# A change to a kernel

A Trainium2 kernel in raw Bass. Each change is traced through the code before it is run; then its result is given, and at the end why.

## The inputs

From the reference program:

~~~python
D_MODEL = 1024
BATCH = 1
SEQ = 512
DEPTH = 2
GRID_W = 64
CTX_LEN = 256
NORM_EPS = 1e-6
NA_HEADS = 8
NA_HEAD_DIM = 64
NA_WIDTH = NA_HEADS * NA_HEAD_DIM
NA_MAX_ROWS = 8
NA_COLS = 16
HY_WIDTH = D_MODEL - NA_WIDTH
HY_ORDER = 2
HY_SHORT = 3
HY_EMB = 33
HY_BANDS = (HY_EMB - 1) // 2
HY_FFN = 64
HY_MIN_DECAY = math.log(1e-2) / 1.5
HY_MAX_DECAY = math.log(1e-2) / 0.3
EVEN_IN = 3 * NA_WIDTH + (HY_ORDER + 1) * HY_WIDTH
RW_HEAD = 64
RW_HEADS = D_MODEL // RW_HEAD
RW_DECAY_LORA = 64
RW_AAA_LORA = 64
RW_GATE_LORA = 160
RW_GN_EPS = 64e-5
FFN_HIDDEN = -(-8 * D_MODEL // (3 * 256)) * 256
N_EVEN = (DEPTH + 1) // 2
N_ODD = DEPTH // 2
kernel_name = 'hybrid_natten_hyena_rwkv7_dit'
~~~

The reference program's inputs, by name, type and shape:

~~~text
x: float32 [1, 512, 1024]
c: float32 [1, 1024]
ctx: float32 [1, 256, 1024]
c_ctx: float32 [1024]
mod_w: float32 [2, 1024, 6144]
mod_b: float32 [2, 6144]
norm_g: float32 [2, 4, 1024]
ffn_w1: float32 [2, 1024, 2816]
ffn_w3: float32 [2, 1024, 2816]
ffn_w2: float32 [2, 2816, 1024]
mix_w_in: float32 [1, 1024, 3072]
mix_w_out: float32 [1, 1024, 1024]
na_rpb: float32 [1, 8, 15, 31]
hy_short_w: float32 [1, 3, 1536]
hy_short_b: float32 [1, 1536]
hy_pos_w1: float32 [1, 33, 64]
hy_pos_b1: float32 [1, 64]
hy_pos_w2: float32 [1, 64, 64]
hy_pos_b2: float32 [1, 64]
hy_pos_w3: float32 [1, 64, 2048]
hy_sin_freq: float32 [1, 64]
hy_skip: float32 [1, 2, 512]
rw_mu: float32 [1, 6, 1024]
rw_w_rkv: float32 [1, 3, 1024, 1024]
rw_w_o: float32 [1, 1024, 1024]
rw_w0: float32 [1, 2, 1024]
rw_w1: float32 [1, 2, 1024, 64]
rw_w2: float32 [1, 2, 64, 1024]
rw_a0: float32 [1, 2, 1024]
rw_a1: float32 [1, 2, 1024, 64]
rw_a2: float32 [1, 2, 64, 1024]
rw_g1: float32 [1, 1024, 160]
rw_g2: float32 [1, 160, 1024]
rw_k_k: float32 [1, 1024]
rw_k_a: float32 [1, 1024]
rw_r_k: float32 [1, 2, 16, 64]
rw_ln_w: float32 [1, 1024]
rw_ln_b: float32 [1, 1024]
~~~

## The kernel

This version passes the check below. Parts that the changes do not touch are left out, as marked.

~~~python
import concourse.bass as bass
from concourse import mybir
from contextlib import ExitStack
import numpy as np
import math
F32 = mybir.dt.float32
F32R = mybir.dt.float32r
ALU = mybir.AluOpType
ACT = mybir.ActivationFunctionType
AX_X = mybir.AxisListType.X
D = 1024
L = 512
C = 256
T = L + C
CT = D // 128
F = 2816
FT = F // 128
HALF = T // 2
GRID = 64
ROWS = L // GRID
WIN = 16
NH = 8
HW = 512
# ... lines 24 to 27 left out
CH = 64
# ... lines 29 to 36 left out
def shape_constants():
    f4 = np.float32
    t = {}
    i = np.arange(128)
# ... lines 41 to 55 stand in the diff
        t[f"dft{n}"] = np.ascontiguousarray(
            m.reshape(4, n // 128, 128, n).transpose(2, 0, 1, 3)).astype(f4)
    bands = (EMB - 1) // 2
    feats, cols = [], []
    for n in (L, C):
        pos = np.arange(n, dtype=f4)
        tt = np.linspace(0.0, 1.0, n, dtype=f4)
        ang = f4(2.0 * math.pi / n) * pos[:, None] * np.linspace(1e-4, bands - 1, bands, dtype=f4)[None, :]
        feats.append(np.concatenate([tt[:, None], np.cos(ang), -np.sin(ang)], -1).T)
# ... lines 65 to 87 left out
def hybrid_dit_kernel(nc, a, out):
    ctx = ExitStack()
    with ctx:
        def sb(name, shape, dt=F32):
            return ctx.enter_context(nc.sbuf_tensor(name, shape, dt))
        def sem(name):
            return ctx.enter_context(nc.semaphore(name))
        PS = ctx.enter_context(nc.psum_tensor("PS", [128, 8, 512], F32))
        NROWS = (80, 96, 104, 80)
        PBASE = (0, 80, 176, 280)
        with ExitStack() as places:
            _, HR, YR, _, WRR, TMPR = (places.enter_context(nc.sbuf_tensor(name, shape, F32R)) for name, shape in (
# ... lines 100 to 105 left out
        X = sb("X", [128, CT, T])
        Hraw = sb("Hraw", [128, CT * HP])
        H = Hraw[:, 0:CT * T].rearrange("p (c t) -> p c t", c=CT)
        Hpad = Hraw[:, :].rearrange("p (c t) -> p c t", c=CT)
        Y = sb("Y", [128, CT, T])
        Yf = Y[:, :, :].rearrange("p c t -> p (c t)")
        P = sb("P", [128, 24, T])
        Pf = P[:, :, :].rearrange("p c t -> p (c t)")
        WR = sb("WR", [128, SLOTS, SLOT_K, 128])
        WRf = WR[:, :, :, :].rearrange("p s k m -> p (s k m)")
        TMPN = 9624
        TMP = sb("TMP", [128, TMPN])
        ident = sb("ident", [128, 128])
        ones = sb("ones", [128, 128])
        PC = sb("PC", [128, sum(NROWS)])
        modT = sb("modT", [128, 2, 48, 2])
# ... lines 122 to 128 stand in the diff
                views.append(base[:, at:at + n])
                at += n
            assert at <= base.shape[1], (at, base.shape)
# ... lines 132 to 137 stand in the diff
        def halves(bank, n=T):
            if n == T:
                return PS[:, bank:bank + 2, 0:HALF]
            return PS[:, bank, 0:n]
        def as_halves(ap, n=T):
            return ap.rearrange("p (h t) -> p h t", h=2) if n == T else ap
        def segs(n=T):
            return ((0, L, 0), (L, T, 1)) if n == T else ((0, L, 0),)
        passed = sem("passed")
# ... lines 147 to 152 left out
        mod_mm = sem("mod_mm")
        mod_row = sem("mod_row")
        mod_cols = sem("mod_cols")
        mod_added = sem("mod_added")
# ... lines 157 to 171 left out
        SQ, ROOT, SCL, GATE, _ = carve(TMP, [2 * T, T, 2 * T, 2 * T, 0])
        SQ = SQ.rearrange("p (s t) -> p s t", s=2)
        SCL = SCL.rearrange("p (s t) -> p s t", s=2)
        GATE = GATE.rearrange("p (s t) -> p s t", s=2)
# ... lines 176 to 185 left out
        def dense_load(sp, d, first=False):
# ... lines 187 to 204 left out
        H_R = HR[:, 0:CT * T].rearrange("p (c t) -> p c t", c=CT)
        WH = TMPR[:, 7 * T:7 * T + SLOTS * 1024].rearrange("p (s k m) -> p s k m", s=SLOTS, m=128)
        weights_hi = sem("weights_hi")
        weights_split = sem("weights_split")
# ... lines 209 to 253 left out
        def dense_evict_act(act, d):
            if d.kind != "gate":
                act.sem_inc(d.unit_free, d.units)
            with act.Fori(0, d.groups) as i:
                for u in range(d.units):
                    last_slot = u if d.kind == "plain" else (2 * u if d.kind == "gate" else 2 * u + 1)
                    bank = 2 * u if d.kind == "plain" else 4 * u
# ... lines 261 to 264 left out
                    else:
                        act.wait_ge(consts_in, CONST_DMAS)
                        dst = d.dest[:, bass.ds(d.units * i + u, 1), 0:d.n].rearrange("p a t -> p (a t)")
                        nc.scalar.activation(as_halves(dst, d.n), halves(bank, d.n), ACT.Copy)\
                          .then_inc(d.unit_free, 1)
        def gate_evict_dve(v, d, silu_base):
            v.sem_inc(d.unit_free, d.units)
            with v.Fori(0, d.groups) as i:
                for u in range(2):
                    v.wait_ge(slots_used, 4 * d.base + 4 * i + 2 * u + 2)
                    v.wait_ge(silu_ready, silu_base + 2 * i + u + 1)
                    dst = d.dest[:, bass.ds(2 * i + u, 1), 0:d.n].rearrange("p a t -> p (a t)")
# ... lines 277 to 296 left out
        def norm_scale_dve(v, q, src, n, residual=None, split=None, gains=0, between=None):
# ... lines 298 to 308 left out
            for t in range(CT):
                if residual is None and t >= 2:
                    v.wait_ge(normed, NORMED_BASE[q] + t - 1)
                ins = nc.vector.tensor_tensor(as_halves(SCL[:, t % 2, 0:n], n), as_halves(src(t), n),
                                              halves(2, n), ALU.mult)
                ins.then_inc(scaled, 1)
# ... lines 315 to 326 left out
        def norm_shift_act(act, q, n, l, k, dest, split=None):
            def upper(t):
                hi, raw, _, before = split
                act.wait_ge(normed, NORMED_BASE[q] + t + 1)
                nc.scalar.activation(hi(t), raw(t), ACT.Copy).then_inc(input_hi, 1)
            for t in range(CT):
# ... lines 333 to 335 left out
                for s0, s1, w in segs(n):
                    j = (0 if k == 0 else 24) + t
                    last = nc.scalar.activation(dest(t, s0, s1), SCL[:, t % 2, s0:s1], ACT.Identity,
                                                bias=modT[:, l, j, w:w + 1], scale=DER[:, l, k, w, t:t + 1])
# ... lines 340 to 343 left out
        class Chain:
            def __init__(self, eng, s, per=0):
                self.eng, self.s, self.per, self.k, self.turn = eng, s, per, 0, 0
            def start(self, i):
                assert i is None or self.k in (0, self.per), (self.k, self.per)
                self.turn, self.k = i * self.per, 0
            def link(self, ins):
                self.k += 1
                ins.then_inc(self.s, 1)
# ... lines 353 to 582 stand in the diff
        HPM, ZT, T4, DEC = carve(HYA, [2 * 4 * HW, 4 * HW, 4 * HW, 2 * HW])
        HPM = HPM.rearrange("p (a k w) -> p a k w", a=2, k=4)
        YRI = HPM
# ... lines 586 to 588 left out
        DF, HIDT, DELTA, TIMES, PW1, PW2, PM, RN = carve(TMP, [8192, T, HW, 12, HID, HID, 4, 8])
        PW3, AB = carve(Yf, [4 * HW, 8 * HW])
        AB = AB.rearrange("p (a k w) -> p a k w", a=2, k=4)
# ... lines 592 to 615 left out
        z_mm = sem("z_mm")
        zmul_done = sem("zmul_done")
        y_ready = sem("y_ready")
# ... lines 619 to 625 stand in the diff
                             (PM[0:HID, 1:2], a["hy_pos_b2"].rearrange("a n -> n a")),
                             (PM[0:HID, 2:3], a["hy_sin_freq"].rearrange("a n -> n a"))):
                sp.dma_start(dst, src).then_inc(hy_in, 16)
            sp.dma_start(dft(L), a["dft512"]).then_inc(dft_in, 16)
            sp.wait_ge(conv3_done, 12)
            sp.dma_start(FEATS[0:EMB, :], a["feats"]).then_inc(feats_in, 16)
            sp.wait_ge(conv_mm, 8)
            sp.dma_start(dft(C), a["dft256"]).then_inc(dft_in, 16)
# ... lines 634 to 658 left out
        def mlp_act(act):
            for k, dst in enumerate((HIDP, HIDT)):
                act.wait_ge(mlp_arg, k + 1)
                nc.scalar.activation(dst[0:HID, :], ARG[0:HID, :], ACT.Sin).then_inc(mlp_hid, 1)
# ... lines 663 to 794 left out
        NMOD = 6
# ... lines 796 to 798 left out
        MOD_SUM, MOD_TURN = 6, 7
# ... lines 800 to 851 left out
        def mod_cols_dve(v, g):
# ... lines 853 to 856 left out
            dst = modT[:, l, 16 * part:16 * part + 16, :].rearrange("p (j q) w -> p q j w", j=4)
            src = PS[:, MOD_TURN, :].rearrange("p (q j r) -> p q j r", q=4, j=4)[:, :, :, 0:2]
# ... lines 859 to 867 left out
        def inputs_dve(v):
            nc.vector.memset(CS[:, :, :], 0.0).then_inc(c_silu, 1)
            nc.vector.memset(small[:, 0:1], EPS).then_inc(consts_set, 1)
            nc.vector.memset(small[:, 1:2], -1.0).then_inc(consts_set, 1)
            nc.vector.memset(small[:, 3:4], GN_EPS).then_inc(consts_set, 1)
            v.wait_ge(params_in, 16)
        IN_TILES = 24
        IN_UNITS = 3
        def late_chunks(t):
            return range(len(LATE) * t // IN_TILES, len(LATE) * (t + 1) // IN_TILES)
        def inproj_sp(sp):
            for t in range(IN_TILES):
                if t >= SLOTS:
                    sp.wait_ge(slots_used, t - SLOTS + 1)
                sp.dma_start(WR[:, t % SLOTS, 0:CT, :], inproj.w[t]).then_inc(w_full[t % SLOTS], 16)
# ... lines 883 to 888 left out
        def inproj_pe(pe):
            for t in range(IN_TILES):
                u = t % IN_UNITS
                if t >= IN_UNITS:
                    pe.wait_ge(inproj.unit_free, t - IN_UNITS + 1)
                pe.wait_ge(weights_split, t + 1)
                for k in range(CT):
# ... lines 896 to 898 left out
                    for p, (w, x) in enumerate(((w_hi, inproj.rhs(k)), (w_hi, inproj.lo(k)), (w_lo, inproj.rhs(k)))):
                        for b in range(2):
                            last = nc.tensor.matmul(PS[:, 2 * u + b, 0:HALF], w, x[:, HALF * b:HALF * b + HALF],
# ... lines 902 to 907 left out
            mod_turn_pe(pe, NMOD - 1)
        def inproj_act(act):
# ... lines 910 to 917 stand in the diff
        consts_set = sem("consts_set")
        def output_pe(pe, updates):
# ... lines 920 to 928 left out
        def output_act(act):
            for k in range(4):
                for h in range(2):
                    act.wait_ge(out_T, 2 * k + h + 1)
                    nc.scalar.activation(Yf[:, 1024 * k + 512 * h:1024 * k + 512 * h + 512],
                                         PS[:, 2 * (k % 3) + 2 + h, :], ACT.Copy).then_inc(out_sb, 1)
        def output_sp(sp):
            for k in range(4):
                sp.wait_ge(out_sb, 2 * k + 2)
                sp.dma_start(out[0, 128 * k:128 * k + 128, :], Yf[:, 1024 * k:1024 * k + 1024]).then_inc(stored, 16)
            sp.wait_ge(stored, 64)
        Hf = lambda t, s0, s1: H[:, t, s0:s1]
        inproj = Dense("inproj", "plain", 6, 0, a["mix_w_in"], lambda k: H_R[:, k, :], P,
# ... lines 942 to 946 left out
        def padded(t, s0, s1, shift=0):
            at = s0 + (1 if s0 < L else 2) + shift
            return Hpad[:, t, at:at + s1 - s0]
        XX = Y
        MIX = (P[:, 16:24, :], TMP[:, 0:CT * T].rearrange("p (c t) -> p c t", c=CT))
# ... lines 952 to 962 left out
        key = Dense("key", "plain", 2, 26, a["rw_w_rkv"][1], lambda k: MIX[0][:, k, :], P[:, 0:8, :])
# ... lines 964 to 997 left out
        def mixes_dve(v):
            v.wait_ge(pads_set, 3)
            for t in range(CT):
                v.wait_ge(normed, NORMED_BASE[4] + t + 1)
                for s0, s1, _ in segs():
                    ins = nc.vector.tensor_tensor(XX[:, t, s0:s1], padded(t, s0, s1, -1), padded(t, s0, s1, 1), ALU.add)
                ins.then_inc(xx_ready, 1)
                v.wait_ge(xx_ready, 2 * t + 1)
                for s0, s1, _ in segs():
                    ins = nc.vector.scalar_tensor_tensor(XX[:, t, s0:s1], XX[:, t, s0:s1], 0.5, padded(t, s0, s1),
# ... lines 1008 to 1025 left out
        TC = 64
# ... lines 1027 to 1029 left out
        BK = 16
# ... lines 1031 to 1036 left out
        BVT, XY, WI, OBV, MT, NE, RSTEP, YTS, YS, FIN, EB, GTS, BLK, YB, PROD, XB = carve(
# ... lines 1038 to 1051 left out
        MT, NE = (x.rearrange("p (e w j t) -> p e w j t", e=2, w=2, j=6) for x in (MT, NE))
# ... lines 1053 to 1083 left out
        class Marks(dict):
# ... lines 1085 to 1092 left out
            def done(self, ins, name, n):
                self.made += 1
                assert self[name, n] == self.made, (name, n)
                ins.then_inc(self.sem, 1)
# ... lines 1097 to 1112 left out
        AC = Marks(act_done, (
# ... lines 1114 to 1120 left out
        FRONT_FREE = {"l00": (AC, "t00"), "l01": (AC, "t01"), "l10": (AC, "t10"), "l11": (AC, "t11"),
# ... lines 1122 to 1126 left out
            return 4 + 2 * (FRONT_TURN[name, n] % 2)
        def back_bank(name):
            return 2 * (BACK.index(name) % 2)
# ... lines 1130 to 1137 stand in the diff
        def projections_sp(sp):
            tiles = [(w, d, m) for w, d in enumerate((value, key, recept)) for m in range(CT)]
            def keep(w, d, m):
                sp.wait_ge(d.unit_free, d.units + m + 1)
                sp.dma_start(vkr_dram[w, m, :, 0:d.n], d.dest[:, m, 0:d.n]).then_inc(vkr_out, 16)
            for t, (w, d, m) in enumerate(tiles):
# ... lines 1144 to 1149 left out
        def scan_sp(sp):
# ... lines 1151 to 1155 left out
            for dst, src in ((HONES, a["headones"]), (IDENT2, a["ident2"]), (MK, a["grammask"]), (LV, a["levelmask"]),
                             (RUN, a["run"])):
                sp.dma_start(dst, src).then_inc(scan_in, 16)
            w2, a2 = (a[name][0].rearrange("e r (c d) -> c (e r) d", d=128) for name in ("rw_w2", "rw_a2"))
            g2, g2s = (a["rw_g2"][0, r0:r1, :].rearrange("r (c d) -> c r d", d=128) for r0, r1 in ((0, 128), (128, GLORA)))
            for i, n, c in ROUNDS:
# ... lines 1162 to 1170 left out
                if here(n):
                    sp.wait_ge(dve_done, DV["mA_1", n])
                    blocks = AM[:, n % 2].rearrange("p e h j t -> p (e h j) t")
                    for p in range(2):
                        for b in range(4):
                            at = 64 * p + BK * b
                            sp.dma_start(blk_dram[:, :, p, b].rearrange("e x s t -> s (e x) t"),
                                         blocks[at:at + BK, :, BK * b:BK * b + BK]).then_inc(blk_out, 16)
# ... lines 1179 to 1187 left out
                if here(n):
# ... lines 1189 to 1197 left out
                    for p in range(2):
                        for b in range(4):
                            at = 64 * p + BK * b
# ... lines 1201 to 1204 left out
        def scan_pool(pool):
            sub = Chain(pool, sub_step)
            for _, n, _ in ROUNDS:
# ... lines 1208 to 1221 left out
                for s in range(BK - 1):
                    m, back = BK - 1 - s, 256 + BK * (BK - 1 - s)
                    rows, cols = s + 1, BK - 1 - s
                    at = BK * s + s + 1
# ... lines 1226 to 1721 left out
        inproj.done = IN_TILES
# ... lines 1723 to 1729 left out
        Hl = lambda t: H[:, t, 0:L]
        SPLIT = {0: (inproj.rhs, Yt, inproj.lo, 0), 2: (gate0.rhs, Yt, gate0.lo, CT),
                 6: (gate1.rhs, Hl, gate1.lo, 2 * CT)}
        block = ctx.enter_context(nc.Block())
        @block.sync
# ... lines 1735 to 1744 stand in the diff
            dense_load(sp, down0)
            mixes_sp(sp)
# ... lines 1747 to 1752 left out
        @block.tensor
        def _(pe):
# ... lines 1755 to 1764 stand in the diff
            dense_pe(pe, outproj)
            norm_pe(pe, 1, T, lambda e: None)
            norm_pe(pe, 2, T, lambda e: None)
            split_dense_pe(pe, gate0, inproj.groups, CT)
            pe.wait_ge(gate0.unit_free, gate0.done)
# ... lines 1770 to 1775 left out
            pe.wait_ge(value.unit_free, value.done)
            dense_pe(pe, key, (mix_ready, 32))
            pe.wait_ge(key.unit_free, key.done)
            dense_pe(pe, recept, (mix_ready, 40))
            pe.wait_ge(recept.unit_free, recept.done)
# ... lines 1781 to 1788 left out
            pe.wait_ge(gate1.unit_free, gate1.done)
# ... lines 1790 to 1793 left out
        def _(act):
# ... lines 1795 to 1805 left out
            norm_squares_act(act, 1, lambda t: Y[:, t, :], T, lambda e, t: e.wait_ge(outproj.unit_free, outproj.done))
# ... lines 1807 to 1811 left out
            norm_squares_act(act, 3, lambda t: Y[:, t, :], T, lambda e, t: e.wait_ge(down0.unit_free, down0.done))
# ... lines 1813 to 1821 left out
            norm_squares_act(act, 5, Hl, L, lambda e, t: e.wait_ge(mixout.unit_free, mixout.done))
# ... lines 1823 to 1827 left out
            norm_squares_act(act, 7, Hl, L, lambda e, t: e.wait_ge(down1.unit_free, down1.done))
            output_act(act)
        @block.gpsimd
        def _(pool):
# ... lines 1832 to 1835 left out
            for at in (0, L + 1, T + 2):
                nc.gpsimd.memset(Hpad[:, :, at:at + 1], 0.0).then_inc(pads_set, 1)
            scan_pool(pool)
            split_weights_pool(pool, gate1, inproj.groups + gate0.groups)
        @block.vector
        def _(v):
            chain = Chain(v, dve_step)
            inputs_dve(v)
# ... lines 1844 to 1850 stand in the diff
            norm_scale_dve(v, 1, lambda t: Y[:, t, :], T, residual=(0, 1), gains=2)
            norm_scale_dve(v, 2, lambda t: X[:, t, :], T, split=SPLIT[2])
# ... lines 1853 to 1862 left out
_INS = ["x", "c", "ctx", "c_ctx", "mod_w", "mod_b", "norm_g", "ffn_w1", "ffn_w3", "ffn_w2", "mix_w_in", "mix_w_out",
        "na_rpb", "hy_short_w", "hy_short_b", "hy_pos_w1", "hy_pos_b1", "hy_pos_w2", "hy_pos_b2", "hy_pos_w3",
        "hy_sin_freq", "hy_skip", "rw_mu", "rw_w_rkv", "rw_w_o", "rw_w0", "rw_w1", "rw_w2", "rw_a0", "rw_a1",
# ... lines 1866 to 1876 stand in the diff
    for name in ("mix_w_in", "mix_w_out", "rw_w_o"):
        out[name] = tiles(x[name][0]).transpose(2, 1, 0, 3)
    out["rw_w_rkv"] = tiles(x["rw_w_rkv"][0]).transpose(0, 3, 2, 1, 4)
    return {name: np.ascontiguousarray(v) for name, v in out.items()}
# ... lines 1881 to 1896 left out
~~~

## The check

Each version is built for the chip and then run in the instruction-level simulator with its race detector on. The run must end, and the outputs must be finite and agree with the reference within bounds. A version can fail by a data race, a semaphore race, a deadlock, NaN or inf, wrong values, a read of memory that it has not written, or a refusal by the build. The simulator fills memory that was never written with NaN and refuses most reads of bytes that still belong to an earlier tile.

## Change 1, to the kernel above

~~~diff
--- before.py
+++ after.py
@@ -41,15 +41,6 @@
     t["ident"] = np.eye(128, dtype=f4)
     t["ones"] = np.full((128, 128), 1.0 / D, f4)
     t["headones"] = (i[:, None] // 64 == i[None, :] // 64).astype(f4)
-    u = np.zeros((64, 3 * GRID - 1), f4)
-    for m in range(2 * WIN - 1):
-        for r in range(2):
-            u[32 * r + m, GRID * (r + 1) + WIN - 2 - m] = 1.0
-    t["pick"] = u
-    col = np.arange(GRID)
-    start = np.clip(col - WIN // 2, 0, GRID - WIN)
-    inside = (col[None, :] >= start[:, None]) & (col[None, :] < start[:, None] + WIN)
-    t["window"] = np.tile(np.where(inside, 0.0, -1e30), (2, 1)).astype(f4)
     for n in (L, C):
         th = np.pi * np.outer(np.arange(n), 2 * np.arange(n) + 1) / (2 * n)
         m = np.stack([np.cos(th), np.sin(th), np.cos(th).T / n, np.sin(th).T / n])
@@ -122,7 +113,7 @@
         DER = sb("DER", [128, 2, 4, 2, 8])
         small = sb("small", [128, 64])
         CS = sb("CS", [128, CT, 32])
-        EXTRA = sb("extra", [128, 4 * 64 + T])
+        EXTRA = sb("extra", [128, 2304])
         def carve(base, sizes):
             views, at = [], 0
             for n in sizes:
@@ -132,6 +123,8 @@
             return views
         def col(k):
             return PC[:, k:k + 1]
+        def strided(ap, *dims):
+            return bass.AP(ap.tensor, ap.offset, [list(ap.ap[0])] + [list(d) for d in dims])
         G_COL = lambda l, k, t: 16 + (l * 4 + k) * 8 + t
         SW_COL, SB_COL, SKIP_COL, MU_COL = (PBASE[2] + x for x in (0, 36, 48, 56))
         W0_COL, A0_COL, KK_COL, KA_COL, RK_COL, LNW_COL, LNB_COL = (PBASE[3] + x for x in (0, 16, 32, 40, 48, 64, 72))
@@ -353,230 +346,238 @@
                 self.eng.wait_ge(self.s, self.turn + self.k)
             def end(self):
                 assert self.k == self.per, (self.k, self.per)
-        QP, KP, VP, VT, SC, ST = carve(WRf, [T, T, T, T, 2 * T, 16])
-        SC = SC.rearrange("p (s t) -> p s t", s=2)
-        VT = VT.rearrange("p (k c) -> p k c", k=6)
-        ND = 2 * ROWS - 1
-        BIAS, BP = carve(TMP, [NH * ND * GRID, 2 * ND * GRID])
-        BIAS = BIAS.rearrange("p (x j) -> p x j", j=GRID)
-        PT, PTC, RPL, RP, PICK, WINDOW = carve(Yf, [6 * L, 2 * C, 2 * WIN - 1, NH * ND, 3 * GRID - 1, GRID])
-        PT = PT.rearrange("p (k t) -> p k t", k=6)
-        PTC = PTC.rearrange("p (k t) -> p k t", k=2)
-        ITEMS = [(hh, t) for hh in range(2) for t in range(6)]
-        bias_in = sem("bias_in")
-        rpb_T = sem("rpb_T")
-        rpb_ready = sem("rpb_ready")
-        bias_mm = sem("bias_mm")
-        bias_ready = sem("bias_ready")
-        values_in = sem("values_in")
-        pair_in = sem("pair_in")
+        PAIRS = NH // 2
+        STEPS = 6 * PAIRS
+        KEYCOL = (0, 8, 24, 32)
+        SC, PT, ST = carve(WRf, [4 * L, 4 * L, 32])
+        SC = SC.rearrange("p (s t) -> p s t", s=4)
+        PT = PT.rearrange("p (s k q) -> p s k q", s=4, k=4)
+        ST = ST.rearrange("p (s x) -> p s x", s=4)
+        VT, _ = carve(Yf, [2 * 10 * 128, 0])
+        VT = VT.rearrange("p (b k c) -> p b k c", b=2, k=10)
+        BIAS = (EXTRA, TMP[:, 0:2304])
+        bias_in = [sem(f"bias_in{b}") for b in range(2)]
+        bias_zero = sem("bias_zero")
         scores_done = sem("scores_done")
         max_ready = sem("max_ready")
+        attn_step = sem("attn_step")
         exp_done = sem("exp_done")
+        inv_ready = sem("inv_ready")
         probs_ready = sem("probs_ready")
         tr_done = sem("tr_done")
         tr_evicted = sem("tr_evicted")
+        v_done = sem("v_done")
+        v_evicted = sem("v_evicted")
         pv_done = sem("pv_done")
         attn_out = sem("attn_out")
-        attn_step = sem("attn_step")
+        conv3_begun = sem("conv3_begun")
+        conv3_step = sem("conv3_step")
         conv3_done = sem("conv3_done")
-        conv3_step = sem("conv3_step")
-        def bias_pe(pe):
-            pe.wait_ge(bias_in, 48)
+        def latent(u):
+            return u % 6 < 4
+        def queries(tile, u):
+            return tile[..., 128 * (u % 6):128 * (u % 6) + 128]
+        def by_column(tile, u):
+            return tile[..., 0:L].rearrange("p (r c) -> p r c", c=GRID)[:, :, 16 * (u % 6):16 * (u % 6) + 16]
+        def local_keys(tile, u):
+            at = ROWS * KEYCOL[u % 6]
+            return tile[..., at:at + 256]
+        VBATCH = (range(0, 4), range(4, 8), range(8, 10))
+        def attn_sp(sp):
+            for i in range(PAIRS):
+                if i == 1:
+                    sp.wait_ge(mod_mm, CT * NMOD)
+                    sp.wait_ge(weights_split, IN_TILES)
+                    sp.wait_ge(inproj.unit_free, inproj.done)
+                if i >= 2:
+                    sp.wait_ge(max_ready, 2 * (6 * (i - 2) + 4))
+                sp.dma_start(BIAS[i % 2][:, 0:2048], a["bias"][i]).then_inc(bias_in[i % 2], 16)
+        def attn_pe(pe):
+            def scores(u):
+                i = u // 6
+                q, k = P[:, i, :], P[:, 4 + i, :]
+                for hh in range(2):
+                    if u >= 2:
+                        pe.wait_ge(exp_done, 2 * (u - 2) + hh + 1)
+                for hh in range(2):
+                    r = slice(64 * hh, 64 * hh + 64)
+                    if latent(u):
+                        nc.tensor.matmul(PS[:, 2 * (u % 2) + hh, 0:256], queries(q[r], u), local_keys(k[r], u),
+                                         start=True, stop=True)
+                for hh in range(2):
+                    r = slice(64 * hh, 64 * hh + 64)
+                    at = 256 if latent(u) else 0
+                    nc.tensor.matmul(PS[:, 2 * (u % 2) + hh, at:at + 256], queries(q[r], u), k[r, L:T],
+                                     start=True, stop=True).then_inc(scores_done, 1)
+            def values(i, b):
+                v = P[:, 8 + i, :]
+                if 3 * i + b:
+                    pe.wait_ge(v_evicted, 3 * i + b)
+                for k in VBATCH[b]:
+                    src = v[:, L + 128 * (k - 8):L + 128 * (k - 8) + 128] if k >= 8 else \
+                        local_keys(v, k // 2)[:, 128 * (k % 2):128 * (k % 2) + 128]
+                    last = nc.tensor.transpose(PS[:, 7, 128 * (k % 4):128 * (k % 4) + 128], src, ident[:, :])
+                last.then_inc(v_done, 1)
+            def transposes(u):
+                for hh in range(2):
+                    if u:
+                        pe.wait_ge(tr_evicted, 2 * (u - 1) + hh + 1)
+                    pe.wait_ge(probs_ready, 2 * u + hh + 1)
+                    for k in range(4 if latent(u) else 2):
+                        last = nc.tensor.transpose(PS[:, 4 + hh, 128 * k:128 * k + 128],
+                                                   SC[:, (2 * u + hh) % 4, 128 * k:128 * k + 128], ident[:, :])
+                    last.then_inc(tr_done, 1)
+            def weighted(u):
+                i = u // 6
+                if u >= 2:
+                    pe.wait_ge(attn_out, u - 1)
+                pe.wait_ge(v_evicted, 3 * i + 3)
+                chunks = (2 * (u % 6), 2 * (u % 6) + 1, 8, 9) if latent(u) else (8, 9)
+                for hh in range(2):
+                    pe.wait_ge(tr_evicted, 2 * u + hh + 1)
+                for n, k in enumerate(chunks):
+                    for hh in range(2):
+                        c = slice(64 * hh, 64 * hh + 64)
+                        last = nc.tensor.matmul(PS[c, 6, 128 * (u % 2):128 * (u % 2) + 128], VT[:, i % 2, k, c],
+                                                PT[:, (2 * u + hh) % 4, n, :], start=n == 0, stop=n == len(chunks) - 1)
+                last.then_inc(pv_done, 1)
             pe.wait_ge(inproj.unit_free, inproj.done)
-            nc.tensor.transpose(PS[0:2 * WIN - 1, 0, 0:NH * ND], RPL[0:NH * ND, :], ident[0:NH * ND, 0:NH * ND])\
-              .then_inc(rpb_T, 1)
-            pe.wait_ge(rpb_ready, 3)
-            for g in range(GRID // 4):
-                if g >= 4:
-                    pe.wait_ge(bias_ready, g - 3)
-                for q in range(4):
-                    j = 4 * g + q
-                    last = nc.tensor.matmul(PS[:, 4 + g % 4, 120 * q:120 * q + 120],
-                                            PICK[0:64, GRID - 1 - j:3 * GRID - 1 - j], RP[0:64, :],
-                                            start=True, stop=True)
-                last.then_inc(bias_mm, 1)
-        def bias_dve(v):
-            v.wait_ge(inproj.unit_free, inproj.done)
-            nc.vector.memset(RP[0:64, :], 0.0).then_inc(rpb_ready, 1)
-            v.wait_ge(rpb_ready, 1)
-            v.wait_ge(rpb_T, 1)
-            rp = RP.rearrange("p (h d) -> p h d", h=NH)
-            src = PS[0:2 * WIN - 1, 0, 0:NH * ND].rearrange("p (h d) -> p h d", h=NH)
-            nc.vector.tensor_copy(rp[0:2 * WIN - 1, :, :], src).then_inc(rpb_ready, 1)
-            nc.vector.tensor_copy(rp[32:32 + 2 * WIN - 1, :, 1:ND], src[:, :, 0:ND - 1]).then_inc(rpb_ready, 1)
-            for g in range(GRID // 4):
-                v.wait_ge(bias_mm, g + 1)
-                w = WINDOW[:, 4 * g:4 * g + 4].unsqueeze(1).broadcast_to([128, 120, 4])
-                nc.vector.tensor_tensor(BIAS[:, :, 4 * g:4 * g + 4],
-                                        PS[:, 4 + g % 4, 0:480].rearrange("p (q x) -> p x q", q=4), w, ALU.add)\
-                  .then_inc(bias_ready, 1)
+            scores(0)
+            scores(1)
+            pe.wait_ge(mod_added, NMOD)
+            for b in range(3):
+                values(0, b)
+            for u in range(STEPS):
+                if u + 2 < STEPS:
+                    scores(u + 2)
+                transposes(u)
+                if u:
+                    weighted(u - 1)
+                if u % 6 >= 3 and u // 6 + 1 < PAIRS:
+                    values(u // 6 + 1, u % 6 - 3)
+            weighted(STEPS - 1)
+        def attn_act(act):
+            def exponent(u, hh):
+                s = (2 * u + hh) % 4
+                act.wait_ge(max_ready, 2 * u + hh + 1)
+                if latent(u):
+                    dst = SC[:, s, 0:L]
+                    src = dst
+                else:
+                    dst, src = SC[:, s, 0:256], PS[:, 2 * (u % 2) + hh, 0:256]
+                nc.scalar.activation(dst, src, ACT.Exp, bias=ST[:, s, 1:2], accum_out=ST[:, s, 2:3]).then_inc(exp_done, 1)
+            def evict(u, hh):
+                if u >= 2:
+                    act.wait_ge(pv_done, u - 1)
+                act.wait_ge(tr_done, 2 * u + hh + 1)
+                n = 4 if latent(u) else 2
+                nc.scalar.activation(PT[:, (2 * u + hh) % 4, 0:n, :].rearrange("p k q -> p (k q)"),
+                                     PS[:, 4 + hh, 0:128 * n], ACT.Copy).then_inc(tr_evicted, 1)
+            def out(u):
+                act.wait_ge(pv_done, u + 1)
+                src = PS[:, 6, 128 * (u % 2):128 * (u % 2) + 128]
+                h = H[:, u // 6, :]
+                if latent(u):
+                    src, dst = src.rearrange("p (r c) -> p r c", c=16), by_column(h, u)
+                else:
+                    dst = queries(h, u)
+                nc.scalar.activation(dst, src, ACT.Copy)\
+                  .then_inc(attn_out, 1)
+            def values(i, b):
+                if b == 0 and i >= 2:
+                    act.wait_ge(pv_done, 6 * (i - 1))
+                act.wait_ge(v_done, 3 * i + b + 1)
+                ks = VBATCH[b]
+                nc.scalar.activation(VT[:, i % 2, ks[0]:ks[-1] + 1, :].rearrange("p k c -> p (k c)"),
+                                     PS[:, 7, 0:128 * len(ks)], ACT.Copy).then_inc(v_evicted, 1)
+            def conv3_begin(i, j):
+                act.wait_ge(scores_done, 2 * (6 * i + 6))
+                act.wait_ge(v_done, 3 * i + 3)
+                nc.scalar.activation(P[:, 4 * j + i, :], P[:, 12 + 4 * j + i, :], ACT.Identity,
+                                     scale=col(SW_COL + 12 + 4 * j + i), bias=col(SB_COL + 4 * j + i))\
+                  .then_inc(conv3_begun, 1)
+            for b in range(3):
+                values(0, b)
+            for hh in range(2):
+                exponent(0, hh)
+            for hh in range(2):
+                exponent(1, hh)
+            for u in range(STEPS):
+                for hh in range(2):
+                    if u + 2 < STEPS:
+                        exponent(u + 2, hh)
+                    evict(u, hh)
+                if u:
+                    out(u - 1)
+                if u % 6 >= 3 and u // 6 + 1 < PAIRS:
+                    values(u // 6 + 1, u % 6 - 3)
+                if u >= 6 and u % 6 < 3:
+                    conv3_begin(u // 6 - 1, u % 6)
+            out(STEPS - 1)
+            for j in range(3):
+                conv3_begin(PAIRS - 1, j)
         def attn_pool(pool):
             pool.wait_ge(inproj.unit_free, inproj.done)
-            with pool.Fori(0, NH // 2) as i:
-                pool.wait_ge(tr_done, 13 * i + 2)
-                pool.sem_inc(passed, 1)
-                nc.gpsimd.tensor_copy(VP, P[:, bass.ds(8 + i, 1), :].rearrange("p a t -> p (a t)"))\
-                  .then_inc(values_in, 1)
-        def attn_pe(pe):
-            pe.sem_inc(tr_done, 2)
-            pe.sem_inc(pv_done, 4)
-            def scores(i, n):
-                hh, t = ITEMS[n]
-                r = slice(64 * hh, 64 * hh + 64)
-                pe.wait_ge(exp_done, 12 * i + n + 1)
-                if t < 4:
-                    nc.tensor.matmul(PS[:, n % 2, 0:L], QP[r, 128 * t:128 * t + 128], KP[r, 0:L],
-                                     start=True, stop=True)
-                nc.tensor.matmul(PS[:, 2 + n % 2, 0:C], QP[r, 128 * t:128 * t + 128], KP[r, L:T],
-                                 start=True, stop=True).then_inc(scores_done, 1)
-            def transposes(i, n):
-                hh, t = ITEMS[n]
-                pe.wait_ge(tr_evicted, 13 * i + n + 2)
-                pe.wait_ge(probs_ready, 12 * i + n + 1)
-                for k in range(6 if t < 4 else 2):
-                    at = 128 * k if t < 4 else L + 128 * k
-                    last = nc.tensor.transpose(PS[:, 4 + k // 3, 128 * (k % 3):128 * (k % 3) + 128],
-                                               SC[:, n % 2, at:at + 128], ident[:, :])
-                last.then_inc(tr_done, 1)
-            def latent_out(i, hh):
-                if hh == 0:
-                    pe.wait_ge(attn_out, 2 * i + 2)
-                pe.wait_ge(tr_evicted, 13 * i + 6 * hh + 4 + 2)
-                for k in range(6):
-                    last = nc.tensor.matmul(PS[64 * hh:64 * hh + 64, 6, 0:L], VT[:, k, 64 * hh:64 * hh + 64],
-                                            PT[:, k, :], start=k == 0, stop=k == 5)
-                last.then_inc(pv_done, 1)
-            def context_out(i, hh):
-                pe.wait_ge(tr_evicted, 13 * i + 6 * hh + 6 + 2)
-                for k in range(2):
-                    last = nc.tensor.matmul(PS[64 * hh:64 * hh + 64, 7, 0:C], VT[:, 4 + k, 64 * hh:64 * hh + 64],
-                                            PTC[:, k, :], start=k == 0, stop=k == 1)
-                last.then_inc(pv_done, 1)
-            pe.wait_ge(bias_ready, GRID // 4)
-            with pe.Fori(0, NH // 2) as i:
-                pe.wait_ge(pair_in, 2 * i + 2)
-                scores(i, 0)
-                pe.wait_ge(values_in, i + 1)
-                pe.wait_ge(tr_evicted, 13 * i + 1)
-                for k in range(6):
-                    last = nc.tensor.transpose(PS[:, 4 + k // 3, 128 * (k % 3):128 * (k % 3) + 128],
-                                               VP[:, 128 * k:128 * k + 128], ident[:, :])
-                last.then_inc(tr_done, 1)
-                for n in range(12):
-                    if n < 11:
-                        scores(i, n + 1)
-                    transposes(i, n)
-                    if n % 6 == 4:
-                        latent_out(i, n // 6)
-                    if n == 6:
-                        context_out(i, 0)
-                context_out(i, 1)
-        def attn_act(act):
-            act.sem_inc(exp_done, 2)
-            act.sem_inc(tr_evicted, 1)
-            def evict(i, n):
-                hh, t = ITEMS[n]
-                if t in (0, 4):
-                    act.wait_ge(pv_done, 4 * i + (3 if t == 0 else 4) + 2 * hh)
-                act.wait_ge(tr_done, 13 * i + n + 4)
-                if t < 4:
-                    nc.scalar.activation(PT[:, :, 128 * t:128 * t + 128].rearrange("p (h k) c -> p h k c", h=2),
-                                         halves(4).rearrange("p h (k c) -> p h k c", k=3), ACT.Copy)\
-                      .then_inc(tr_evicted, 1)
+            pool.wait_ge(mod_mm, CT * NMOD)
+            for b in range(2):
+                nc.gpsimd.memset(BIAS[b][:, 2048:2304], 0.0).then_inc(bias_zero, 1)
+            for u in range(STEPS):
+                for hh in range(2):
+                    s = (2 * u + hh) % 4
+                    pool.wait_ge(inv_ready, 2 * u + hh + 1)
+                    probs = SC[:, s, 0:L if latent(u) else 256]
+                    nc.gpsimd.tensor_scalar(probs, probs, ST[:, s, 3:4], None, ALU.mult).then_inc(probs_ready, 1)
+        def attn_dve(v):
+            chain = Chain(v, attn_step)
+            def maximum(u, hh):
+                s = (2 * u + hh) % 4
+                v.wait_ge(scores_done, 2 * u + hh + 1)
+                if u >= 2:
+                    v.wait_ge(tr_done, 2 * (u - 2) + hh + 1)
+                ps = PS[:, 2 * (u % 2) + hh, :]
+                if latent(u):
+                    i, at = u // 6, 1024 * hh + 256 * (u % 6)
+                    v.wait_ge(bias_zero, 2)
+                    v.wait_ge(bias_in[i % 2], 16 * (i // 2 + 1))
+                    b = BIAS[i % 2]
+                    chain.link(nc.vector.tensor_tensor_reduce(
+                        out=SC[:, s, :].rearrange("p (x t) -> p x t", x=2), in0=ps.rearrange("p (x t) -> p x t", x=2),
+                        in1=strided(b[:, at:at + 1], (2048 - at, 2), (1, 256)), scale=1.0, scalar=-3e38,
+                        op0=ALU.add, op1=ALU.max, accum_out=ST[:, s, 0:1]))
                 else:
-                    nc.scalar.activation(PTC[:, :, 128 * (t - 4):128 * (t - 4) + 128],
-                                         PS[:, 4, 0:256].rearrange("p (k c) -> p k c", k=2), ACT.Copy)\
-                      .then_inc(tr_evicted, 1)
-            act.wait_ge(inproj.unit_free, inproj.done)
-            with act.Fori(0, NH // 2) as i:
-                for dst, at, by in ((QP, 0, CH ** -0.5), (KP, 4, 1.0)):
-                    nc.scalar.activation(dst, P[:, bass.ds(at + i, 1), :].rearrange("p a t -> p (a t)"), ACT.Copy,
-                                         scale=by).then_inc(pair_in, 1)
-                for n, (hh, t) in enumerate(ITEMS):
-                    st = ST[:, 8 * (n % 2):8 * (n % 2) + 8]
-                    act.wait_ge(max_ready, 12 * i + n + 1)
-                    if t < 4:
-                        nc.scalar.activation(SC[:, n % 2, 0:L], SC[:, n % 2, 0:L], ACT.Exp, bias=st[:, 2:3],
-                                             accum_out=st[:, 3:4])
-                    nc.scalar.activation(SC[:, n % 2, L:T], PS[:, 2 + n % 2, 0:C], ACT.Exp, bias=st[:, 2:3],
-                                         accum_out=st[:, 4:5]).then_inc(exp_done, 1)
-                    if n == 0:
-                        act.wait_ge(tr_done, 13 * i + 3)
-                        act.wait_ge(pv_done, 4 * i + 4)
-                        nc.scalar.activation(VT[:, :, :].rearrange("p (h k) c -> p h k c", h=2),
-                                             halves(4).rearrange("p h (k c) -> p h k c", k=3), ACT.Copy)\
-                          .then_inc(tr_evicted, 1)
-                    else:
-                        evict(i, n - 1)
-                evict(i, 11)
-        ATTN_LINKS = 1 + 8 * 4 + 4 * 3
-        def attn_dve(v):
-            v.sem_inc(attn_out, 2)
-            v.wait_ge(bias_ready, GRID // 4)
-            chain = Chain(v, attn_step, ATTN_LINKS)
-            def maximum(i, n):
-                hh, t = ITEMS[n]
-                st = ST[:, 8 * (n % 2):8 * (n % 2) + 8]
-                v.wait_ge(scores_done, 12 * i + n + 1)
-                v.wait_ge(tr_done, 13 * i + n + (2 if n >= 2 else 1))
-                v.sem_inc(passed, 1)
-                if t < 4:
-                    bp = BP[:, (hh * ND + 7 - 2 * t) * GRID:(hh * ND + 15 - 2 * t) * GRID]
-                    ins = nc.vector.tensor_tensor_reduce(
-                        out=SC[:, n % 2, 0:L], in0=PS[:, n % 2, 0:L], in1=bp, scale=1.0, scalar=-3e38,
-                        op0=ALU.add, op1=ALU.max, accum_out=st[:, 0:1])
-                    chain.link(ins)
-                    chain.link(nc.vector.reduce_max(st[:, 1:2], PS[:, 2 + n % 2, 0:C], AX_X))
-                    nc.vector.scalar_tensor_tensor(st[:, 2:3], st[:, 0:1], st[:, 1:2], small[:, 1:2],
-                                                   ALU.max, ALU.mult).then_inc(max_ready, 1)
-                else:
-                    chain.link(nc.vector.reduce_max(st[:, 1:2], PS[:, 2 + n % 2, 0:C], AX_X))
-                    nc.vector.tensor_scalar(st[:, 2:3], st[:, 1:2], -1.0, None, ALU.mult).then_inc(max_ready, 1)
-            def normalise(i, n):
-                hh, t = ITEMS[n]
-                st = ST[:, 8 * (n % 2):8 * (n % 2) + 8]
-                v.wait_ge(exp_done, 12 * i + n + 3)
-                if t < 4:
-                    chain.link(nc.vector.tensor_tensor(st[:, 5:6], st[:, 3:4], st[:, 4:5], ALU.add))
-                else:
-                    chain.link(nc.vector.tensor_copy(st[:, 5:6], st[:, 4:5]))
-                chain.link(nc.vector.reciprocal(st[:, 6:7], st[:, 5:6]))
-                at = 0 if t < 4 else L
-                nc.vector.tensor_scalar(SC[:, n % 2, at:T], SC[:, n % 2, at:T], st[:, 6:7], None, ALU.mult)\
-                  .then_inc(probs_ready, 1)
-            def conv3(i, j, step):
-                src = P[:, bass.ds(12 + 4 * j + i, 1), :].rearrange("p a t -> p (a t)")
-                dst = P[:, bass.ds(4 * j + i, 1), :].rearrange("p a t -> p (a t)")
-                tap = PC[:, bass.ds(SW_COL + 12 * (1, 0, 2)[step] + 4 * j + i, 1)]
-                if step == 0:
-                    v.wait_ge(pair_in, 2 * i + 2)
-                    v.wait_ge(values_in, i + 1)
-                    nc.vector.tensor_scalar(dst, src, tap, PC[:, bass.ds(SB_COL + 4 * j + i, 1)], ALU.mult, ALU.add)\
-                      .then_inc(conv3_step, 1)
-                    return
-                v.wait_ge(conv3_step, 6 * i + 2 * j + step)
-                for s0, s1, _ in segs():
-                    here, there = (slice(s0 + 1, s1), slice(s0, s1 - 1))[::1 if step == 1 else -1]
-                    ins = nc.vector.scalar_tensor_tensor(dst[:, here], src[:, there], tap, dst[:, here],
-                                                         ALU.mult, ALU.add)
-                ins.then_inc(conv3_step if step == 1 else conv3_done, 1)
-            with v.Fori(0, NH // 2) as i:
-                chain.start(i)
-                chain.link(nc.vector.tensor_scalar(BP.rearrange("p (x j) -> p x j", j=GRID),
-                                                   BIAS[:, bass.ds(2 * ND * i, 2 * ND), :], 1.0, None, ALU.mult))
-                maximum(i, 0)
-                for n in range(12):
-                    normalise(i, n)
-                    if n < 11:
-                        maximum(i, n + 1)
-                    if 1 <= n < 10:
-                        conv3(i, (n - 1) // 3, (n - 1) % 3)
-                v.wait_ge(pv_done, 4 * i + 8)
-                for b, s0, s1 in ((6, 0, L), (7, L, T)):
-                    nc.vector.tensor_scalar(H[:, bass.ds(i, 1), s0:s1].rearrange("p a t -> p (a t)"),
-                                            PS[:, b, 0:s1 - s0], 1.0, None, ALU.mult).then_inc(attn_out, 1)
-                chain.end()
+                    chain.link(nc.vector.reduce_max(ST[:, s, 0:1], ps[:, 0:256], AX_X))
+                nc.vector.tensor_scalar(ST[:, s, 1:2], ST[:, s, 0:1], -1.0, None, ALU.mult).then_inc(max_ready, 1)
+            def inverse(u, hh):
+                s = (2 * u + hh) % 4
+                v.wait_ge(exp_done, 2 * u + hh + 1)
+                nc.vector.reciprocal(ST[:, s, 3:4], ST[:, s, 2:3]).then_inc(inv_ready, 1)
+            def conv3(i, j):
+                src, dst = P[:, 12 + 4 * j + i, :], P[:, 4 * j + i, :]
+                for step, (begun, n) in enumerate(((conv3_begun, 3 * i + j + 1), (conv3_step, 3 * i + j + 1))):
+                    v.wait_ge(begun, n)
+                    for s0, s1, _ in segs():
+                        here, there = (slice(s0 + 1, s1), slice(s0, s1 - 1))[::1 if step == 0 else -1]
+                        ins = nc.vector.scalar_tensor_tensor(dst[:, here], src[:, there],
+                                                             col(SW_COL + 24 * step + 4 * j + i), dst[:, here],
+                                                             ALU.mult, ALU.add)
+                    ins.then_inc(conv3_done if step else conv3_step, 1)
+            v.wait_ge(inproj.unit_free, inproj.done)
+            for u in range(2):
+                for hh in range(2):
+                    maximum(u, hh)
+            for hh in range(2):
+                inverse(0, hh)
+            for u in range(STEPS):
+                for hh in range(2):
+                    if u + 2 < STEPS:
+                        maximum(u + 2, hh)
+                for hh in range(2):
+                    if u + 1 < STEPS:
+                        inverse(u + 1, hh)
+                if u >= 6 and u % 6 < 3:
+                    conv3(u // 6 - 1, u % 6)
+            for j in range(3):
+                conv3(PAIRS - 1, j)
         RUNS = [(L, 0, 0, 0), (L, 0, 1, 1), (C, L, 0, 2), (C, L, 1, 3)]
         CUM = [0, 4, 8, 10, 12]
         HYA = Pf[:, 12 * T:24 * T]
@@ -619,7 +620,7 @@
         conv_mm = sem("conv_mm")
         z_done = sem("z_done")
         def hyena_sp(sp):
-            sp.wait_ge(attn_out, 2 + NH)
+            sp.wait_ge(attn_out, STEPS)
             for dst, src in ((HIDT_IN[0], a["deltas"]), (TIMES, a["times"]), (PW1[0:EMB, :], a["hy_pos_w1"][0]),
                              (PW2[0:HID, :], a["hy_pos_w2"][0]), (PW3[0:HID, :], a["hy_pos_w3"][0]),
                              (PM[0:HID, 0:1], a["hy_pos_b1"].rearrange("a n -> n a")),
@@ -910,8 +911,17 @@
             for t in range(IN_TILES):
                 act.wait_ge(slots_used, t + 1)
                 act.wait_ge(consts_in, CONST_DMAS)
-                nc.scalar.activation(as_halves(P[:, t, :]), halves(2 * (t % IN_UNITS)), ACT.Copy)\
-                  .then_inc(inproj.unit_free, 1)
+                b = 2 * (t % IN_UNITS)
+                if t < 12:
+                    groups, scale = (4, CH ** -0.5) if t < 4 else (8, 1.0)
+                    for r0, r1, bank in ((0, 6, 0), (6, ROWS, 1)):
+                        dst = P[:, t, 0:L].rearrange("p (x r c) -> p r x c", x=groups, r=ROWS)[:, r0:r1]
+                        src = PS[:, b + bank, 0:GRID * (r1 - r0)].rearrange("p (r x c) -> p r x c", r=r1 - r0, x=groups)
+                        nc.scalar.activation(dst, src, ACT.Copy, scale=scale)
+                    nc.scalar.activation(P[:, t, L:T], PS[:, b + 1, 128:HALF], ACT.Copy, scale=scale)\
+                      .then_inc(inproj.unit_free, 1)
+                else:
+                    nc.scalar.activation(as_halves(P[:, t, :]), halves(b), ACT.Copy).then_inc(inproj.unit_free, 1)
                 for n in late_chunks(t):
                     if n % CT == CT - 1:
                         mod_row_act(act, LATE[n][0])
@@ -1130,8 +1140,6 @@
         def order(e):
             c, l = list(range(NLAT, NCH)), list(range(NLAT))
             return c + l if e == 0 else c[::-1] + l[::-1]
-        def strided(ap, *dims):
-            return bass.AP(ap.tensor, ap.offset, [list(ap.ap[0])] + [list(d) for d in dims])
         ROUNDS = [(it, it + 1, it + 2) for it in range(-2, CT)]
         def here(n):
             return 0 <= n < CT
@@ -1735,10 +1743,7 @@
         def _(sp):
             inputs_sp(sp)
             inproj_sp(sp)
-            sp.wait_ge(inproj.unit_free, inproj.done)
-            for dst, src in ((RPL[0:NH * ND, :], a["na_rpb"].rearrange("a h d m -> (a h d) m")),
-                             (PICK[0:64, :], a["pick"]), (WINDOW, a["window"])):
-                sp.dma_start(dst, src).then_inc(bias_in, 16)
+            attn_sp(sp)
             hyena_sp(sp)
             dense_load(sp, outproj)
             dense_load(sp, gate0)
@@ -1755,10 +1760,9 @@
             norm_pe(pe, 0, T, lambda e: e.wait_ge(consts_in, CONST_DMAS))
             mod_early_pe(pe)
             inproj_pe(pe)
-            bias_pe(pe)
             attn_pe(pe)
             mlp_pe(pe)
-            pe.wait_ge(attn_out, 2 + NH)
+            pe.wait_ge(attn_out, STEPS)
             pe.wait_ge(conv3_done, 12)
             hyena_pe(pe)
             pe.wait_ge(z_done, 16)
@@ -1844,7 +1848,6 @@
             norm_scale_dve(v, 0, lambda t: X[:, t, :], T, split=SPLIT[0], between=lambda: mod_cols_dve(v, 0))
             for g in range(1, NMOD):
                 mod_cols_dve(v, g)
-            bias_dve(v)
             attn_dve(v)
             mlp_dve(v, chain)
             hyena_dve(v, chain)
@@ -1866,11 +1869,22 @@
         "rw_a2", "rw_g1", "rw_g2", "rw_k_k", "rw_k_a", "rw_r_k", "rw_ln_w", "rw_ln_b"]
 PARAMS = ("c", "c_ctx", "norm_g", "mod_b", "hy_short_w", "hy_short_b", "hy_skip", "rw_mu", "rw_w0", "rw_a0", "rw_k_k",
           "rw_k_a", "rw_r_k", "rw_ln_w", "rw_ln_b")
+def neighbourhood_bias(rpb):
+    row, col = np.arange(ROWS), np.arange(GRID).reshape(4, 16)
+    key = np.array([0, 8, 24, 32])[:, None] + np.arange(32)
+    first = np.clip(col - WIN // 2, 0, GRID - WIN)[:, :, None]
+    inside = (key[:, None] >= first) & (key[:, None] < first + WIN)
+    at = np.where(inside, key[:, None] - col[:, :, None] + WIN - 1, 2 * WIN - 1)
+    down = row[None, :] - row[:, None] + ROWS - 1
+    padded = np.pad(rpb, ((0, 0), (0, 0), (0, 1)), constant_values=-1e30)
+    table = padded[:, down[None, :, None, None, :, None], at.reshape(4, 1, 16, 4, 1, 8)]
+    return table.reshape(NH // 2, 2, 4, 128, 256).transpose(0, 3, 1, 2, 4).reshape(NH // 2, 128, 2048)
 def layouts(x):
     tiles = lambda w: w.reshape(*w.shape[:-2], w.shape[-2] // 128, 128, w.shape[-1] // 128, 128)
     out = {name: v for name, v in x.items() if name not in PARAMS + ("x", "ctx")}
     out["params"] = np.concatenate([x[name].reshape(-1, 128) for name in PARAMS]).T
     out["tokens"] = np.concatenate([x["x"][0], x["ctx"][0]]).T.reshape(CT, 128, T).transpose(1, 0, 2)
+    out["bias"] = neighbourhood_bias(out.pop("na_rpb")[0])
     out["mod_w"] = x["mod_w"].reshape(2, CT, 128, 3, 2048).transpose(0, 3, 1, 2, 4).reshape(6, CT, 128, 2048)
     for name in ("ffn_w1", "ffn_w3", "ffn_w2"):
         out[name] = tiles(x[name]).transpose(0, 3, 2, 1, 4)
~~~

### Trace

1. The diff in order.
 - Constants `pick` and `window` go. `EXTRA` grows from 1024 to 2304 floats. `strided` moves up.
 - Attention is rewritten: 24 units of 2 heads, SC/PT/ST in WR, VT in Yf, BIAS in EXTRA and `TMP[:, 0:2304]`. Scores use banks 0-3, transposes 4-5, weighted sums 6, values 7. There are new semaphores.
 - conv3 starts on ScalarE.
 - Waits on `attn_out` become `STEPS`.
 - `inproj_act` permutes Q/K/V columns and scales Q.
 - The block bodies call `attn_sp` and drop the bias stage.
 - Host code builds `bias`.

2. Space. X 6144, Hraw about 6168, Y 6144, P 18432, TMP 9624, the small tensors 1256 and EXTRA 2304 give about 50072 floats, plus WR. WR had to hold 4T+2T+16 = 4624 already, and 4*11*128 = 5632 would suit F tiles. That makes 55704 floats, 222816 B, against 229376 B. The growth is 5120 B. WR's size and other tensors are left out, so no refusal is shown. SC, PT and ST take 2048+2048+128 = 4224, less than the old 4624.

3. Do the permuted columns agree? `HALF` = 384 = 6 rows of 64, so bank 0 holds rows 0-5; bank 1 holds rows 6-7 in 0:128 and context in 128:384. For Q, x=4, r=8, c=16, so tile u is columns 16u..16u+15. For K, x=8, c=8; `KEYCOL` 0, 8, 24, 32 gives starts 0, 64, 192, 256, each 256 long. Query columns 32-47 have windows from 24 to 54, inside keys 24..55; columns 48-63 have windows 40..63, inside 32..63. They agree.

4. Bias values. `at` is key-col+15 inside and 31 outside, where the padded column is -1e30. `down` is key row - query row + 7, as in the removed `BP` slice. The transpose gives offset 1024*hh+256*t. `strided` with step `2048 - at` reaches the zeros at 2048:2304. Both score halves get the right addend.

5. Bias writes. Pair 0 goes into EXTRA without a wait; any other early users of EXTRA would be in left-out lines. Pair 1 into TMP waits for `mod_mm`, the splits and `inproj.unit_free`. Pair 2 waits `max_ready` 8, which is the four latent units of pair 0, two heads each; pair 3 waits 20... by `2 * (6 * 1 + 4)` = 20, units 0-9. Each `bias_in[b]` has one DMA in flight while waited on, so no increment can be mistaken. The zeros are waited for by `bias_zero` 2.

6. SC slots. `maximum(2, 0)` writes slot 0 after `tr_done` 1, the transposes of unit 0 head 0. The exponent waits `max_ready`, inverse waits `exp_done`, GpSimd waits `inv_ready`, and TensorE waits `probs_ready`. The chain closes. Score bank 0 for unit 2 is rewritten after `exp_done` 1 and 2; DVE read it before the exponent ran. GpSimd touches only SBUF.

7. Deadlock? At iteration u: `scores(u+2)` needs exp(u); `maximum(u+2)` needs that and the transposes of u; those need evictions of u-1 and probabilities of u, whose inverse is issued in iteration u-1. ScalarE `exponent(u+2, 0)` precedes `evict(u, 0)`, but needs transposes u, which need evictions u-1. The last, u=23, has no further scores. No cycle.

8. PT, VT and bank 7. `evict(u)` waits `pv_done` u-1, the reader of unit u-2. VT at pair 2 waits `pv_done` 6, all of pair 0. Each value batch waits for the previous `v_evicted`. `mod_added` 6 is awaited before bank 7 is taken. Closed.

9. Bank 6. `weighted(u)` writes columns 128*(u%2) and `out(u)` reads the same half. The guard is `pe.wait_ge(attn_out, u - 1)`, which means out(0) to out(u-2) are done. Is `out(u-1)`, a read of the other half of bank 6, ordered before `weighted(u)`? ScalarE issues, in iteration u, evict(u,0), evict(u,1), out(u-1). `weighted(u)` waits `tr_evicted` 2u+2, which is evict(u,1), just before that out. Trip u=1: out(0) needs `pv_done` 1; weighted(1) needs `v_evicted` 3 and `tr_evicted` 4, with no `attn_out` wait at all. In between TensorE runs scores(4), needing exp of unit 2, and transposes of unit 2, needing `tr_evicted` 4 and `probs_ready` 6. Exponents of unit 2 are in ScalarE's iteration 0, before out(0). So no path orders them.
 Trip u=12: `attn_out` 11 means out(10); out(11) follows evict(12,1) and is free. Last u=23: `attn_out` 22 leaves out(22) free.

10. Does that matter? The columns are disjoint, so values would be right byte for byte. But the Trainium skill's page on PSUM says two engines on one bank and one 32-partition quadrant collide even at disjoint columns, reads included, and that the guard must be by bank. Both accesses span partitions of all four quadrants. Every other pair in this attention uses different banks or a full wait.

11. conv3. `conv3_begin(i, j)` overwrites P[4j+i] after `scores_done` 12i+12 and `v_done` 3i+3, so Q, K, V of pair i are dead. Taps are +12, +0, +24 as before. `attn_out` 24 now arrives before the last conv3, but FEATS waits `conv3_done` 12 and `hyena_pe` too; a possible early DEC write is in left-out lines.

12. Weighing. Layout, bias, slots and progress hold. The remaining fault is bank 6: TensorE's `weighted(u)` beside ScalarE's `out(u-1)`, ordered by nothing from u=1 on. It depends on no data. The doubt is whether the detector judges by bank or by bytes, and whether the two overlap in simulated time. The forecast is a PSUM bank conflict, with moderate confidence.

Verdict before the run: it fails with a data race (chance of passing: 50 in 100).

### Result

The version failed with a data race.

~~~text
PsumBankConflict: PSUM bank conflict (core 0): PE WRITE(PS) and the earlier Activation READ(PS) both use PSUM bank 6, partitions 0-31, and nothing orders them: the earlier instruction is Activation instruction #104 and engine PE is only synchronized with Activation instructions through #103.
Prior Instruction I-13092 : ACT Activation wait:S[pv_done]>=1 out=[dt.float32@Hraw_set:[[6168, 128], [64, 8], [1, 16]]] in=[dt.float32@PS_set+3072:[[4096, 128], [1, 128]], 0, 1, 0] func=ActivationFunctionType.Copy  update:S[attn_out]++1
Current Instruction I-2486 :  PE Matmult wait:S[tr_evicted]>=4 out=[dt.float32@PS_set+3200:[[4096, 64], [1, 128]]] in=[dt.float32@WR_set+3072:[[5632, 128], [1, 128]], dt.float32@Y_set+256:[[6144, 128], [1, 64]]] start_tensor_calc=True stop_tensor_calc=False tile_size=(128, 64) tile_position=(0, 0) 
~~~

## Trying a fix

Step 9 found this: Activation #104, with pv_done>=1 and PS_set+3072, is `out(0)`; the Matmult with tr_evicted>=4 and PS_set+3200 opens `weighted(1)`. Both use bank 6. The guard must wait for `out(u - 1)`, starting at u=1, rather than for `out(u - 2)`.

~~~diff
--- before.py
+++ after.py
@@ -430,6 +430,6 @@
             def weighted(u):
                 i = u // 6
-                if u >= 2:
-                    pe.wait_ge(attn_out, u - 1)
+                if u:
+                    pe.wait_ge(attn_out, u)
                 pe.wait_ge(v_evicted, 3 * i + 3)
                 chunks = (2 * (u % 6), 2 * (u % 6) + 1, 8, 9) if latent(u) else (8, 9)
~~~

`attn_out` u counts `out(0)` to `out(u - 1)`, so every earlier read of bank 6 precedes `weighted(u)`. No cycle arises: `out(u - 1)` needs only `weighted(u - 1)` and earlier evictions. The main risk is hidden: `attn_out` 24 releases `hyena_sp` before the last conv3, while `DEC` covers part of P tiles 22 and 23. An early write there, likely in left-out lines, could race with `conv3(3, 2)`. Passing is somewhat more likely than not. Chance of passing: 66 in 100.

The patched version passed the check.

The pass confirms that the new wait orders bank 6 at each unit and adds no deadlock in the simulator; the patched version was not run on a chip. It cures the fault, keeps both column halves, and gives up the overlap of `weighted(u)` with `out(u - 1)`. The forecast's "needs only" is false: on ScalarE `exponent(u + 2, hh)` also stands before that `out`. The `DEC` risk guessed at left-out lines; no race showed.

## Why change 1 failed

The deciding rule is in the Trainium skill's page on PSUM: two engines must be kept apart by bank and 32-partition quadrant, disjoint columns included. By the same page a chip is harmed if the two overlap: an error status and wrong data read.

Before the change, `latent_out` waited `pe.wait_ge(attn_out, 2 * i + 2)` at `hh == 0`. With the initial `v.sem_inc(attn_out, 2)`, that covered both `H` copies of the previous pair before bank 6 was written again.

The trace in hindsight. The forecast of the trace was right, by the real cause. Steps 9 and 10 decided it.

Step 2 is false in "SC, PT and ST take 2048+2048+128 = 4224": `carve(WRf, [4 * L, 4 * L, 32])` gives 2048+2048+32 = 4128. It changes nothing. Step 10 is loose in "Both accesses span partitions of all four quadrants": one matmul covers 64 partitions, and the two heads together cover all four. `out` reads all 128, so the conflict stands.

The result settles step 12's doubt: the detector judges by bank, and missing order is enough. Step 2 guessed WR at 5632, which the message confirms. Steps 5 and 11 left any early users of EXTRA and DEC to unprinted lines; the patched version passes with both unchanged.

To carry over. When a change gives two engines separate columns of one PSUM bank, check that every two accesses from different engines that share a 32-partition quadrant of the bank are ordered, not only those on the same columns. Accesses in different quadrants of the bank need no such order.
